# A change to a kernel

A Trainium2 kernel in raw Bass for eight cores. Each change is traced through the code before it is run; then its result is given, and at the end why.

## The inputs

From the reference program:

~~~python
D_MODEL = 1024
BATCH = 4
SEQ = 4096
DEPTH = 1
N_Q_HEADS = 8
N_KV_HEADS = 2
HEAD_DIM = 64
ATTN_WIDTH = N_Q_HEADS * HEAD_DIM
KV_WIDTH = N_KV_HEADS * HEAD_DIM
WINDOW = 128
BLOCK = 128
ROPE_DIM = HEAD_DIM // 4
ROPE_THETA = 500000.0
SSM_WIDTH = D_MODEL // 2
SSM_GROUP = 16
N_SSM_GROUPS = SSM_WIDTH // SSM_GROUP
SSM_STATE = 64
N_DIRS = 2
DT_MIN = 1e-3
DT_MAX = 1e-1
MIX_WIDTH = ATTN_WIDTH + SSM_WIDTH
IN_WIDTH = ATTN_WIDTH + 2 * KV_WIDTH + SSM_WIDTH
D_FF = 2816
CONV_WIDTH = 3
EPS = 1e-6
F32 = jnp.float32
def setup_inputs(seed: int = 0) -> dict:
    key = jax.random.key(seed)
    ks = jax.random.split(key, 24)
    G, P, C = N_SSM_GROUPS, SSM_STATE, SSM_GROUP
    nrm = lambda k, shape: jax.random.normal(k, shape, dtype=F32)
    x = nrm(ks[0], (BATCH, SEQ, D_MODEL))
    norm_mix_g = 1.0 + 0.02 * nrm(ks[1], (DEPTH, D_MODEL))
    w_in = nrm(ks[2], (DEPTH, D_MODEL, IN_WIDTH)) * D_MODEL ** -0.5
    n_idx = jnp.arange(P, dtype=F32)
    a_re = -0.5 + 0.01 * nrm(ks[3], (DEPTH, N_DIRS, G, P))
    a_im = math.pi * n_idx + 0.01 * nrm(ks[4], (DEPTH, N_DIRS, G, P))
    log_step = jax.random.uniform(ks[5], (DEPTH, N_DIRS, G), dtype=F32,
                                  minval=math.log(DT_MIN), maxval=math.log(DT_MAX))
    b_re = nrm(ks[6], (DEPTH, N_DIRS, G, P, C)) * (2.0 * C) ** -0.5
    b_im = nrm(ks[7], (DEPTH, N_DIRS, G, P, C)) * (2.0 * C) ** -0.5
    c_re = nrm(ks[8], (DEPTH, N_DIRS, G, C, P)) * P ** -0.5
    c_im = nrm(ks[9], (DEPTH, N_DIRS, G, C, P)) * P ** -0.5
    d_skip = 0.5 * nrm(ks[10], (DEPTH, G, C))
    w_glu = nrm(ks[11], (DEPTH, SSM_WIDTH, SSM_WIDTH)) * SSM_WIDTH ** -0.5
    sink = 0.5 * nrm(ks[12], (DEPTH, N_Q_HEADS))
    norm_attn_g = 1.0 + 0.02 * nrm(ks[13], (DEPTH, ATTN_WIDTH))
    norm_ssm_g = 1.0 + 0.02 * nrm(ks[14], (DEPTH, SSM_WIDTH))
    w_out = nrm(ks[15], (DEPTH, MIX_WIDTH, D_MODEL)) * MIX_WIDTH ** -0.5
    norm_ffn_g = 1.0 + 0.02 * nrm(ks[16], (DEPTH, D_MODEL))
    w_up = nrm(ks[17], (DEPTH, D_MODEL, 2 * D_FF)) * D_MODEL ** -0.5
    conv_w = nrm(ks[18], (DEPTH, CONV_WIDTH, 2 * D_FF)) * CONV_WIDTH ** -0.5
    conv_b = 0.02 * nrm(ks[19], (DEPTH, 2 * D_FF))
    w_down = nrm(ks[20], (DEPTH, D_FF, D_MODEL)) * D_FF ** -0.5
    norm_final_g = 1.0 + 0.02 * nrm(ks[21], (D_MODEL,))
    return {"x": x, "norm_mix_g": norm_mix_g, "w_in": w_in, "a_re": a_re, "a_im": a_im,
            "log_step": log_step, "b_re": b_re, "b_im": b_im, "c_re": c_re, "c_im": c_im,
            "d_skip": d_skip, "w_glu": w_glu, "sink": sink, "norm_attn_g": norm_attn_g,
            "norm_ssm_g": norm_ssm_g, "w_out": w_out, "norm_ffn_g": norm_ffn_g, "w_up": w_up,
            "conv_w": conv_w, "conv_b": conv_b, "w_down": w_down, "norm_final_g": norm_final_g}
~~~

## The kernel

This version passes the check below. Parts that the changes do not touch are left out, as marked.

~~~python
import contextlib
import numpy as np
import concourse.bass as bass
import concourse.mybir as mybir
from concourse.bass_utils import run_bass_kernel_spmd
F32 = mybir.dt.float32
BF16 = mybir.dt.bfloat16
I32 = mybir.dt.int32
ALU = mybir.AluOpType
AF = mybir.ActivationFunctionType
ADD, SUB, MUL, MIN, MAX = ALU.add, ALU.subtract, ALU.mult, ALU.min, ALU.max
D = 1024
# ... lines 13 to 17 left out
NQKV_G = 5
# ... lines 19 to 39 left out
class Area:
    def __init__(self, nc, lo_kb, hi_kb):
        self.nc, self.cur = nc, SB_BASE + int(lo_kb * 1024)
        self.hi = min(SB_END, SB_BASE + int(hi_kb * 1024))
    def alloc(self, name, shape, dt):
        nbytes = int(np.prod(shape[1:])) * (2 if dt == BF16 else 4)
        nbytes = (nbytes + 63) // 64 * 64
        assert self.cur + nbytes <= self.hi, (name, shape, self.cur, nbytes, self.hi)
        t = self.nc.alloc_sbuf_tensor_at(name, list(shape), dt, offset=self.cur)
        self.cur += nbytes
        return t
    def pair(self, name, shape, dt, n=2):
        return [self.alloc(f"{name}{i}", shape, dt) for i in range(n)]
# ... lines 53 to 59 left out
        before, self.emptied[i] = self.emptied[i], emptied_by
# ... lines 61 to 63 left out
def build_once(known):
# ... lines 65 to 70 left out
    win_d = din("w_in", [D, 1280])
    gains_d = din("gains", [1, 3584])
    gcol_d = din("gcol", [128, 12])
# ... lines 74 to 101 left out
    def semaphore(name):
        return stack.enter_context(nc.semaphore(name))
    pe_done, dve_done, act_done, pool_done = (semaphore(n) for n in ("pe_done", "dve_done", "act_done", "pool_done"))
# ... lines 105 to 115 left out
    def dve_at(*key):
        return ev.at("dve", key)
    def act_at(*key):
        return ev.at("act", key)
    def pool_at(*key):
        return ev.at("pool", key)
    fixed = Area(nc, 0, 5.5)
# ... lines 123 to 135 left out
    gcol = fixed.alloc("gcol", [128, 12], F32)
    nst = fixed.alloc("nst", [128, 3, 32], F32)
    stat = fixed.alloc("stat", [128, 128], F32)
    bbar = Area(nc, 5.5, 9.5).alloc("bbar", [128, 2, 512], F32)
    g_fin = Area(nc, 5.5, 9.5).alloc("g_fin", [128, D], F32)
    ncraw = Area(nc, 9.5, 13.5).alloc("ncraw", [128, 2, 512], F32)
    wglu_bf = Area(nc, 9.5, 13.5).alloc("wglu_bf", [128, 4, 512], BF16)
    braw = Area(nc, 13.5, 17.5).alloc("braw", [128, 2, 512], F32)
    g_ffn = Area(nc, 13.5, 17.5).alloc("g_ffn", [128, D], F32)
    g_att = Area(nc, 17.5, 19.5).alloc("g_att", [128, 512], F32)
    ysJ = Area(nc, 53.5, 87.5).alloc("ysJ", [128, 4, 8, NO], F32)
    uJ = Area(nc, 55.5, 87.5).alloc("uJ", [128, 4, 8, NA], BF16)
    prm_area = Area(nc, 196.25, 207.8)
    prm = prm_area.alloc("prm", [128, 21, 32], F32)
    (P_ARE, P_AIM, P_DT, P_ER, P_TH, P_C, P_S, P_LR, P_LI, P_T0, P_T1, P_T2, P_CR, P_CI, P_R16, P_T3,
     P_T4, P_T5, P_T6, P_T7, P_F16) = range(21)
    pri = prm_area.alloc("pri", [128, 32], I32)
    PW = prm_area.alloc("PW", [128, 2, 32, 17], F32)
    sidx = prm_area.alloc("sidx", [128, 256], F32)
    Cbf = prm_area.alloc("Cbf", [128, 2, 32, 16], BF16)
    def P(i):
# ... lines 157 to 163 stand in the diff
    cosT = pj.pair("cosT", [128, 512], F32)
    sinT = pj.pair("sinT", [128, 512], F32)
    rta = pj.alloc("rta", [128, 512], F32)
    rtb = pj.alloc("rtb", [128, 512], F32)
    qst = pj.pair("qst", [128, 4, 512], BF16)
    kst = pj.pair("kst", [128, 512], BF16)
    vst = [Area(nc, lo, lo + 2).alloc(f"vst{i}", [128, 4, 130], BF16) for i, lo in enumerate((17.5, 51.5))]
    ma = Area(nc, 19.5, 51.5)
    Mc = ma.pair("Mc", [128, 2, 4, 2, 16, 16], BF16, 4)
    sc = Area(nc, 87.5, 180.25)
    Wc = sc.pair("Wc", [128, 2, 4, 2, 16, 16], BF16) + Area(nc, 19.5, 35.5).pair("Wc2_", [128, 2, 4, 2, 16, 16], BF16)
    Ub = sc.pair("Ub", [128, 8, 512], BF16)
    WB = sc.pair("WB", [128, 4, 2, 2, 128], BF16)
    Tt = sc.pair("Tt", [128, 3, 8, 8, 16], BF16)
    Fb = sc.alloc("Fb", [128, 2, 8, 16], BF16)
    cosC = [sc.alloc("cosC0", [128, 4, NC16], F32), sc.alloc("cosC1", [128, 4, 256], F32)]
    sinC = [sc.alloc("sinC0", [128, 4, NC16], F32), sc.alloc("sinC1", [128, 4, 256], F32)]
# ... lines 181 to 189 stand in the diff
    Ew = sc.alloc("Ew", [128, 352], BF16)
    skips = sc.alloc("skips", [128, 32, 16], F32)
    dskc = sc.alloc("dskc", [128, 32], F32)
    qkv = Area(nc, 19.5, 35.5)
    kT = qkv.alloc("kT", [128, T_RP], BF16)
    vaug = qkv.alloc("vaug", [128, 18, 2, 65], BF16)
    qT = Area(nc, 35.5, 53.5).alloc("qT", [128, 4, T_EXT], BF16)
    h2T = Area(nc, 173.5, 207.8).alloc("h2T", [128, 8, T_EXT + 2], BF16)
    wout_bf = Area(nc, 87.5, 103.5).alloc("wout_bf", [128, 8, D], BF16)
    wst_ssm = Area(nc, 173.5, 190).alloc("wst_ssm", [128, 4, D], F32)
    mx = Area(nc, 103.5, 110)
    attn = mx.pair("attn", [128, 512], F32)
    mixT = mx.pair("mixT", [128, 4, 128], BF16)
    mx = Area(nc, 110, 173.5)
    ysgb = mx.alloc("ysgb", [128, 4, 8, NO], BF16)
    ys2 = mx.alloc("ys2", [128, 4, T_EXT], BF16)
    sig = mx.pair("sig", [128, 512], F32, 4)
    sqs = mx.alloc("sqs", [128, 4, 512], F32)
    PT = [mx.pair(f"PT{h}_", [128, 2, 512], BF16, 3) for h in range(2)]
    rden = mx.pair("rden", [128, 8], F32)
    bst = mx.alloc("bst", [128, 8, 17], F32)
    B_RS, B_HLS, B_SQA, B_LNA, B_RSA, B_SQF, B_LNF, B_RSF = range(8)
    mx = Area(nc, 53.5, 87.5)
    xc = mx.pair("xc", [128, D], F32, 3)
    x1 = mx.pair("x1t", [128, D], F32, 3)
    h2b = mx.pair("h2b", [128, D], BF16)
    mixed = mx.pair("mixed", [128, 512], BF16)
    actT = Area(nc, 21.5, 110).alloc("actT", [128, NPAIR, T_OWN], BF16)
    ff = Area(nc, 110, 173.5)
    wub = ff.pair("wub", [128, 8, 256], BF16, 4)
# ... lines 220 to 222 left out
    cv = [ff.pair(f"cv{i}_", [128, TW], F32) for i in range(NC)]
    NPRE = 18
    wdn = ff.pair("wdn", [128, D], BF16, NPRE)
    fd = Area(nc, 173.5, 207.8)
    wdn += fd.pair("wdnl", [128, D], BF16, NPAIR - NPRE)
    x1r = fd.pair("x1r", [128, D], F32)
    x2 = fd.pair("x2", [128, D], F32)
    yo = fd.pair("yo", [128, D], F32)
    jk = fd.alloc("jk", [128, D], BF16)
    wide = nc.alloc_psum_tensor("wide", [128, 6, 512], F32)
    psf = Banks([wide[:, i, :] for i in range(6)])
    bu_ps = [wide[:, 2 * i:2 * i + 2, :].rearrange("p b (q n) -> p (b q) n", n=256) for i in range(2)]
    pst = Banks([wide[:, i, :] for i in (4, 5)])
    ps_s = Banks([wide[:, 2 * i:2 * i + 2, :] for i in range(2)])
    psq = Banks([wide[:, i, :] for i in (4, 5)])
    psb = Banks([nc.alloc_psum_tensor(f"psb{i}", [128, 1024], BF16) for i in range(2)])
    place = {}
    const_in = semaphore("const_in")
    mask_in = semaphore("mask_in")
    u_out = semaphore("u_out")
    U_in = [semaphore(f"U_in{i}") for i in range(2)]
    Yg_out = [semaphore(f"Yg_out{i}") for i in range(NYG)]
    ys_in = semaphore("ys_in")
    w_late = semaphore("w_late")
# ... lines 247 to 253 stand in the diff
    k_out = [semaphore(f"k_out{i}") for i in range(2)]
    v_out = [semaphore(f"v_out{i}") for i in range(2)]
    qkv_in = semaphore("qkv_in")
    xc_in = [semaphore(f"xc_in{i}") for i in range(3)]
    wst_late = semaphore("wst_late")
    g_late = semaphore("g_late")
    x1_out = [semaphore(f"x1_out{i}") for i in range(3)]
    wub_in = [semaphore(f"wub_in{i}") for i in range(4)]
    wdn_in = semaphore("wdn_in")
    wdn_late = semaphore("wdn_late")
    x1r_in = [semaphore(f"x1r_in{i}") for i in range(2)]
    y_out = [semaphore(f"y_out{i}") for i in range(2)]
    N_Q_OUT = [3, 2]
    def qkv_tiles(g):
# ... lines 268 to 270 left out
    def tensor_program(pe):
# ... lines 272 to 289 left out
        def rotated(g, c):
# ... lines 291 to 294 left out
            pe.wait_ge(act_done, act_at("q", g, c))
# ... lines 296 to 298 left out
        for g in range(8):
            hT = hTs[g % 2]
            nn = qkv_tiles(g) * 128 if g < NQKV_G else 0
            if g:
                pe.wait_ge(act_done, act_at("hT", g, 0 if g <= NQKV_G else 2))
                pe.wait_ge(dve_done, dve_at("hT", g, 1 if g <= NQKV_G else 3))
            if nn:
                for c in (0, 4):
                    pf = place["q", g, c] = f_bank("dve", "rta", g, c)
                    for k in range(8):
                        if g == 0 and c == 0:
                            if k == 0:
                                pe.wait_ge(act_done, act_at("hT", 0, 2))
                                pe.wait_ge(dve_done, dve_at("hT", 0, 3))
                            if k % 2:
                                pe.wait_ge(dve_done, dve_at("w_in", k))
                            else:
                                pe.wait_ge(act_done, act_at("w_in", k))
                        ins = pe.matmul(pf[:, 0:nn], w_in_bf[:, k, c * 128:(c + 1) * 128], hT[:, k, 0:nn],
                                        start=(k == 0), stop=(k == 7))
                    ins.then_inc(pe_done, pe_up("q", g, c))
            for c in range(4):
                pf = place["u", g, c] = f_bank("act", "u", g, c)
                for k in range(8):
                    ins = pe.matmul(pf[:], w_in_bf[:, k, 768 + c * 128:896 + c * 128], hT[:, k, :], start=(k == 0),
# ... lines 324 to 329 left out
            if nn:
                for c in (1, 2, 3):
                    pf = place["q", g, c] = f_bank("act", "q", g, c)
                    for k in range(8):
                        ins = pe.matmul(pf[:, 0:nn], w_in_bf[:, k, c * 128:(c + 1) * 128], hT[:, k, 0:nn],
# ... lines 335 to 338 left out
                for j in range(qkv_tiles(g)):
                    pf = place["v", g, j] = f_bank("act", "v", g, j)
                    for k in range(8):
                        ins = pe.matmul(pf[:, 0:128], hT[:, k, j * 128:(j + 1) * 128], w_in_bf[:, k, 640:768],
# ... lines 343 to 354 left out
        def turned_weights(c):
            M = Mc[c]
            for d in range(2):
                pe.wait_ge(dve_done, dve_at("M", c, d))
                for hf in range(2):
                    pb = place["wb", c, d, hf] = b_bank("act", "wb", c, d, hf)
                    for i in range(8):
                        q, ri, sub = 2 * hf + i // 4, i // 2 % 2, i % 2
                        ins = pe.transpose(pb[:, i * 128:(i + 1) * 128], flat(M[:, d, q, ri, 8 * sub:8 * sub + 8, :]), ident[:])
                    ins.then_inc(pe_done, pe_up("wb", c, d, hf))
        def within(c):
            M, W = Mc[c], Wc[c]
            if c == 0:
                pe.wait_ge(act_done, act_at("Cbf", 1))
                pe.wait_ge(dve_done, dve_at("skips"))
            for e in range(2):
# ... lines 371 to 373 left out
                for q in range(4):
                    G = 4 * c + q
                    for ri in range(2):
                        pe.matmul(f4[:, 0, q, :], flat(M[rows, 0, q, ri, 8:16, :]), Cbf[rows, ri, G, :], start=(ri == 0),
                                  stop=(ri == 1), tile_position=at, skip_group_check=True)
                    for ri in range(2):
                        pe.matmul(f4[:, 1, q, :], flat(M[rows, 1, q, ri, 0:8, :]), Cbf[rows, ri, 16 + G, :], start=(ri == 0),
                                  stop=False, tile_position=at, skip_group_check=True)
                    for ri in range(2):
                        pe.matmul(f4[0:16, 1, q, :], M[rows, 0, q, ri, 15, :], Cbf[rows, ri, G, :], start=False,
# ... lines 384 to 387 left out
            for d in range(2):
                pe.wait_ge(dve_done, dve_at("Wc", c, d))
                near, far = (slice(8, 16), slice(0, 8)) if d == 0 else (slice(0, 8), slice(8, 16))
                for e in range(2):
                    rows, at = slice(64 * e, 64 * e + 64), (64 * e, 0)
                    pt = place["T1", c, d, e] = s_bank("act", "T1", c, d, e)
                    for q in range(4):
                        for ri in range(2):
                            ins = pe.matmul(pt[:, q * 128:(q + 1) * 128], flat(M[rows, d, q, ri, near, :]),
                                            flat(W[rows, d, q, ri, far, :]), start=(ri == 0), stop=(ri == 1), tile_position=at,
                                            skip_group_check=True)
                    ins.then_inc(pe_done, pe_up("T1", c, d, e))
            pe.wait_ge(act_done, act_at("F", c, 1))
# ... lines 401 to 411 left out
        def chunk_inputs(c, d):
            n = NC16 if d == 0 else 256
            pe.wait_ge(act_done, act_at("wb", c, d, 1))
            if d == 0:
                pe.wait_ge(U_in[c % 2], 128 * (c // 2 + 1))
            for ri in range(2):
                if c or d:
                    pe.wait_ge(dve_done, dve_at("mm", *((c, 0) if d else (c - 1, 1)), 3))
                for q in range(4):
                    for sub in range(2):
                        for e in range(2):
                            ins = pe.matmul(bu_ps[ri][64 * e:64 * e + 64, q, 0:n], WB[d][:, q, ri, sub, 64 * e:64 * e + 64],
                                            Ub[c % 2][:, 2 * q + e, sub:2 * n:2], start=(sub == 0), stop=(sub == 1),
                                            tile_position=(0, 64 * e), skip_group_check=True)
                ins.then_inc(pe_done, pe_up("bu", c, d, ri))
        def outputs(c):
            pe.wait_ge(dve_done, dve_at("P", c, 1))
            pe.wait_ge(act_done, act_at("T0", c, 1))
            U, T, W = Ub[c % 2], Tt[c % 2], Wc[c]
            for g in range(8):
# ... lines 432 to 434 left out
                          U[:, g, 0:NO].rearrange("p (n s) -> p s n", s=2), start=True, stop=False, skip_group_check=True)
                pe.matmul(py[:, NC16:NO], flat(T[:, 1, g, :, :]), U[:, g, 0:NO:2], start=False, stop=False,
                          skip_group_check=True)
                pe.matmul(py[:, 0:NC16], flat(T[:, 2, g, :, :]), U[:, g, 1:NO:2], start=False, stop=False,
                          skip_group_check=True)
                for d in range(2):
                    for sub in range(2):
                        for ri in range(2):
                            for k in range(2):
                                ins = pe.matmul(py[:, NC16 * sub:NC16 * sub + NC16], flat(W[rows, d, q, ri, 8 * sub:8 * sub + 8, :]),
                                                Pr[d][rows, 2 * ri + k, q, :], start=False,
                                                stop=(d == 1 and ri == 1 and k == 1), tile_position=at, skip_group_check=True)
                ins.then_inc(pe_done, pe_up("y", c, g))
        pe.wait_ge(act_done, act_at("u", 7, 3))
# ... lines 449 to 464 stand in the diff
            tile, before = psq.take(emptied_by)
            if before:
                pe.wait_ge(engine_done[before[0]], ev.at(before[0], before[1:]))
            return tile
        def two_banks(*emptied_by):
            tile, before = ps_s.take(emptied_by)
            if before:
                pe.wait_ge(engine_done[before[0]], ev.at(before[0], before[1:]))
            return tile
        def scores(n, kb):
            if n == 0 and kb == 0:
                pe.wait_ge(qkv_in, 16 * 21)
            if kb >= 0:
                pf = place["s", n, kb] = two_banks("act", "p", n, kb)
# ... lines 479 to 483 left out
        def values(n):
            blocks = [kb for kb in (n - 1, n, n + 1) if kb >= 0]
            pe.wait_ge(act_done, act_at("p", n, n))
# ... lines 487 to 505 left out
        def squares_summed(t):
            pe.wait_ge(act_done, act_at("sqs", t, 3))
# ... lines 508 to 520 left out
        def mixed_out(n, hf):
# ... lines 522 to 525 left out
            for k in (4, 5, 6, 7, 0, 1, 2, 3):
                if k == 0 and hf == 0:
                    pe.wait_ge(act_done, act_at("mixT", n))
# ... lines 529 to 562 left out
        pe.wait_ge(act_done, act_at("h2T", 16))
# ... lines 564 to 587 left out
    def vector_program(v):
# ... lines 589 to 595 left out
        def after(*key):
            v.wait_ge(dve_done, dve_at(*key))
        def settled():
            v.wait_ge(dve_done, ev.count["dve"])
        def tt(out, a, b, op, *key):
            v.tensor_tensor(out=out, in0=a, in1=b, op=op).then_inc(dve_done, dve_up(*key))
        def ts(out, a, s1, s2, op0, op1, *key):
            v.tensor_scalar(out=out, in0=a, scalar1=s1, scalar2=s2, op0=op0, op1=op1).then_inc(dve_done, dve_up(*key))
# ... lines 604 to 606 left out
        ts(angb[:], angb[:], ifr[:, 0:1], None, MUL, ALU.bypass, "an")
        after("an")
        v.tensor_copy(out=angi[:], in_=angb[:]).then_inc(dve_done, dve_up("an_i"))
        after("an_i")
        tt(angb[:], angb[:], angi[:], SUB, "an_r")
        v.wait_ge(act_done, act_at("dt"))
# ... lines 613 to 617 left out
        ts(P(P_T1), P(P_TH), 1.0 / TWO_PI, None, MUL, ALU.bypass, "turns")
# ... lines 619 to 623 left out
        stt(P(P_T1), P(P_T2), -TWO_PI, P(P_TH), MUL, ADD, "ang")
        settled()
        ts(P(P_T1), P(P_T1), PI, -PI, MIN, MAX, "ang2")
# ... lines 627 to 631 left out
        tt(P(P_T4), P(P_T4), P(P_T5), ADD, "lam2")
# ... lines 633 to 635 left out
        ts(P(P_T4), P(P_TH), 16.0 / TWO_PI, None, MUL, ALU.bypass, "f16")
# ... lines 637 to 641 left out
        tt(P(P_F16), P(P_T4), P(P_T5), SUB, "F16")
        v.wait_ge(act_done, act_at("an_h"))
        tt(angs[1][:], angs[1][:], angs[1][:], MUL, "an_h2")
        after("an_h2")
        ts(cosT[0][:], angs[1][:, 0:512], -2.0, 1.0, MUL, ADD, "cosT", 0)
        ts(step[:, 1:2], angs[1][:, 512:513], -2.0, 1.0, MUL, ADD, "step_c")
        v.tensor_copy(out=step[:, 0:1], in_=angs[0][:, 512:513]).then_inc(dve_done, dve_up("step_s"))
        ts(step[:, 2:3], angs[0][:, 512:513], -1.0, None, MUL, ALU.bypass, "step_n")
        v.tensor_copy(out=sinT[0][:], in_=angs[0][:, 0:512]).then_inc(dve_done, dve_up("sinT", 0))
        v.wait_ge(act_done, act_at("half_sin"))
# ... lines 652 to 654 left out
        ts(P(P_C), P(P_T2), -2.0, 1.0, MUL, ADD, "cos")
        settled()
        tt(P(P_LR), P(P_ER), P(P_C), MUL, "lr")
        settled()
        tt(P(P_LI), P(P_ER), P(P_S), MUL, "li")
# ... lines 660 to 668 left out
        ts(P(P_T0), P(P_LR), -1.0, None, ADD, ALU.bypass, "lr1")
# ... lines 670 to 674 left out
        tt(P(P_T1), P(P_T1), P(P_T2), ADD, "c3")
# ... lines 676 to 682 left out
        tt(P(P_T1), P(P_T1), P(P_T2), SUB, "c6")
# ... lines 684 to 691 left out
        for k in (1, 2, 4, 8):
            ar, ai = PW[:, 0, :, 1:k + 1], PW[:, 1, :, 1:k + 1]
            br, bi = (PW[:, ri, :, k:k + 1].to_broadcast([128, 32, k]) for ri in range(2))
            s0, s1, s2, s3 = (t[:, 0:32 * k].rearrange("p (q k) -> p q k", k=k) for t in pwt)
            settled()
            tt(s0, ar, br, MUL, "pw_a", k)
            tt(s1, ai, bi, MUL, "pw_b", k)
            tt(s2, ar, bi, MUL, "pw_c", k)
            tt(s3, ai, br, MUL, "pw_d", k)
            settled()
            tt(PW[:, 0, :, k + 1:2 * k + 1], s0, s1, SUB, "pw_r", k)
            tt(PW[:, 1, :, k + 1:2 * k + 1], s2, s3, ADD, "pw", 2 * k)
        def qkc(ap, ax):
            return ap.unsqueeze(ax).to_broadcast([128, 4, 16, 16])
        def power(ri, d, c, lo, up):
            ap = PW[:, ri, 16 * d + 4 * c:16 * d + 4 * c + 4, lo:lo + 16]
            return qkc(ap if up else ap[:, :, ::-1], 3)
        def coeff(t, ri, d, c):
# ... lines 710 to 728 stand in the diff
                if c >= 2:
                    v.wait_ge(pe_done, pe_at("T1", c - 2, 1, 1))
                lr, li = power(0, d, c, 1, d == 0), power(1, d, c, 1, d == 0)
                nr, ni = coeff(ncraw, 0, d, c), coeff(ncraw, 1, d, c)
                settled()
                tt(mk[0], ni, li, MUL, "W_a", c, d)
                tt(mk[1], nr, lr, MUL, "W_b", c, d)
                tt(mk[2], nr, li, MUL, "W_c", c, d)
                tt(mk[3], ni, lr, MUL, "W_d", c, d)
                after("W_b", c, d)
                tt(W[:, d, :, 0, :, :], mk[0], mk[1], SUB, "W_r", c, d)
                after("W_d", c, d)
                tt(W[:, d, :, 1, :, :], mk[2], mk[3], ADD, "Wc", c, d)
        def norm_group(g):
            gs = slice(4 * g, 4 * g + 4)
            v.wait_ge(act_done, act_at("rms", g))
            v.reciprocal(out=nst[:, 2, gs], in_=nst[:, 1, gs]).then_inc(dve_done, dve_up("rstd", g))
            after("rstd", g)
            for j in range(4):
                if g:
                    v.wait_ge(pe_done, pe_at("tr", g - 1, j))
                ts(hbs[j][:], xts[j][:], nst[:, 2, 4 * g + j:4 * g + j + 1], None, MUL, ALU.bypass, "hb", g, j)
        def odd_transposed(g, j):
            v.wait_ge(pe_done, pe_at("tr", g, j))
            if g >= 2:
                v.wait_ge(pe_done, pe_at(*(("v", g - 2, qkv_tiles(g - 2) - 1) if g - 2 < NQKV_G else ("u", g - 2, 3))))
            v.tensor_copy(out=hTs[g % 2][:, :, j * 128:(j + 1) * 128],
                          in_=place["tr", g, j][:].rearrange("p (k t) -> p k t", k=8)).then_inc(dve_done, dve_up("hT", g, j))
        def next_tables(g):
            cs, sn, ct, st = cosT[g % 2], sinT[g % 2], cosT[1 - g % 2], sinT[1 - g % 2]
            after("rot", g, 4)
            ts(ct[:], cs[:], step[:, 1:2], None, MUL, ALU.bypass, "ct", g)
            ts(st[:], sn[:], step[:, 1:2], None, MUL, ALU.bypass, "st", g)
            after("ct", g)
            stt(ct[:], sn[:], step[:, 2:3], ct[:], MUL, ADD, "cosT", g + 1)
            after("st", g)
            stt(st[:], cs[:], step[:, 0:1], st[:], MUL, ADD, "sinT", g + 1)
        def rotated(g, c):
            n, rows = qkv_tiles(g) * 128, slice(0, 128 if c == 0 else 32)
            out = qst[g % 2][rows, 0, 0:n] if c == 0 else kst[g % 2][rows, 0:n]
            v.wait_ge(act_done, act_at("q", g, c))
            if c == 0:
                after("sinT", g)
                if g:
                    after("rot", g - 1, 4)
            else:
                after("rot", g, 0)
            tt(rta[rows, 0:n], place["q", g, c][rows, 0:n], cosT[g % 2][rows, 0:n], MUL, "rta", g, c)
            v.wait_ge(pe_done, pe_at("r", g, c))
            tt(rtb[rows, 0:n], place["r", g, c][rows, 0:n], sinT[g % 2][rows, 0:n], MUL, "rtb", g, c)
            after("rtb", g, c)
            tt(out, rta[rows, 0:n], rtb[rows, 0:n], ADD, "rot", g, c)
        norm_group(0)
# ... lines 782 to 790 stand in the diff
        def bc(ap):
            return ap.unsqueeze(2).to_broadcast([128, 32, 16])
        t0, t1, t2, t3 = (v3(m[:].rearrange("p q n -> p (q n)")[:, 0:512]) for m in mm)
        tt(t0, v3(braw[:, 0, :]), bc(P(P_CR)), MUL, "bb_a")
        tt(t1, v3(braw[:, 1, :]), bc(P(P_CI)), MUL, "bb_b")
        tt(t2, v3(braw[:, 1, :]), bc(P(P_CR)), MUL, "bb_c")
        tt(t3, v3(braw[:, 0, :]), bc(P(P_CI)), MUL, "bb_d")
        after("bb_d")
        tt(v3(bbar[:, 0, :]), t0, t1, SUB, "bb_r")
        tt(v3(bbar[:, 1, :]), t2, t3, ADD, "bbar")
        for g in range(8):
            if g < 7:
                norm_group(g + 1)
# ... lines 804 to 816 stand in the diff
            if d == 0:
                br, bi = bu_ps[0][:, :, 0:n], bu_ps[1][:, :, 0:n]
            else:
                br, bi = bu_ps[0][:, :, ::-1], bu_ps[1][:, :, ::-1]
            m = [t[:, :, 0:n] for t in mm]
            v.wait_ge(act_done, act_at("tab", c, d))
            v.wait_ge(pe_done, pe_at("bu", c, d, 0))
            settled()
            tt(m[0], br, cs[:], MUL, "mm", c, d, 0)
            tt(m[3], br, sn[:], MUL, "mm", c, d, 1)
            v.wait_ge(pe_done, pe_at("bu", c, d, 1))
            tt(m[1], bi, sn[:], MUL, "mm", c, d, 2)
            tt(m[2], bi, cs[:], MUL, "mm", c, d, 3)
            after("mm", c, d, 2)
            tt(m[0], m[0], m[1], ADD, "wr", c, d)
            after("mm", c, d, 3)
            tt(m[2], m[2], m[3], SUB, "wi", c, d)
            for ri in range(2):
                after("wr" if ri == 0 else "wi", c, d)
                for q in range(4):
                    rho = prm[:, P_R16, 16 * d + 4 * c + q:16 * d + 4 * c + q + 1].to_broadcast([128, n])
                    v.tensor_tensor_scan(out=mm[2 * ri + 1][:, q, 0:n], data0=rho, data1=mm[2 * ri][:, q, 0:n], initial=0.0,
                                         op0=MUL, op1=ADD).then_inc(dve_done, dve_up("z", c, d, ri, q))
# ... lines 840 to 851 left out
            tt(to[2], zi, cs, MUL, "P2", c, d)
            stt(to[1], zi, -1.0, sn, MUL, MUL, "P", c, d)
        for i in range(2):
            v.wait_ge(q_out[i], 16 * N_Q_OUT[i])
            v.wait_ge(k_out[i], 16 * N_Q_OUT[i])
            v.wait_ge(v_out[i], 16 * N_Q_OUT[i])
        v.wait_ge(pe_done, pe_at("u", 7, 3))
        v.wait_ge(act_done, act_at("u", 7, 3))
        v.memset(Pr[0][:, :, :, 0:1], 0.0).then_inc(dve_done, dve_up("Pr0"))
        v.memset(skips[:], 0.0).then_inc(dve_done, dve_up("skips0"))
        v.memset(Ew[:], 0.0).then_inc(dve_done, dve_up("Ew0"))
        after("Ew0")
        v.tensor_copy(out=Ew[:, 112:240], in_=ident[:]).then_inc(dve_done, dve_up("Ew"))
        v.wait_ge(b_in, 96)
        for e in range(2):
# ... lines 867 to 876 stand in the diff
        def masked(n):
            for kb in (n - 1, n + 1):
                if kb >= 0:
                    m = msk[:, 0:128] if kb == n - 1 else msk[:, 128:256]
                    pt = PT[n % 2][kb - n + 1][:].rearrange("p g (j t) -> p (g j) t", j=4)
                    v.wait_ge(act_done, act_at("p", n, kb))
                    tt(pt, pt, m.unsqueeze(1).to_broadcast([128, 8, 128]), MUL, "p", n, kb)
        def attended(n):
            h = n % 2
            for g in range(2):
                o3 = place["o", n, g][:, 0:260].rearrange("p (j d) -> p j d", j=4)
                rd = rden[h][:, 4 * g:4 * g + 4]
                v.wait_ge(pe_done, pe_at("o", n, g))
                tt(rd, o3[:, :, 64], esink[:, 4 * g:4 * g + 4], ADD, "den", n, g)
# ... lines 891 to 900 left out
        def attn_mixed(n):
            h = n % 2
            v.wait_ge(act_done, act_at("rsa", n))
            stt(mixed[h][:], attn[h][:], bst[:, B_RSA, n:n + 1], g_att[:], MUL, MUL, "mixa", n)
        def gated(t):
            w = min(64, NO - 64 * t)
            for co in range(4):
                v.wait_ge(act_done, act_at("sig", t, co))
# ... lines 909 to 911 left out
        def residual(n):
# ... lines 913 to 917 left out
            for hf in range(2):
                v.wait_ge(pe_done, pe_at("x1", n, hf))
                cols = slice(hf * 512, (hf + 1) * 512)
                stt(x1[i][:, cols], place["x1", n, hf][:], bst[:, B_RS, n:n + 1], xc[i][:, cols], MUL, ADD, "x1", n, hf)
        def normed_residual(n):
            v.wait_ge(act_done, act_at("rsf", n))
# ... lines 924 to 929 left out
        for t in range(5):
            gated(t)
            if t == 1:
                v.wait_ge(wst_late, 16)
                for k in range(4):
                    ts(wout_bf[:, 4 + k, :], wst_ssm[:, k, :], gcol[:, k:k + 1], None, MUL, ALU.bypass, "wout", k)
# ... lines 936 to 946 left out
        for p in range(NPAIR):
            for t in range(NT):
                n = min(TW, T_OWN - t * TW)
                i = (p * NT + t) % NC
                for gv in range(2):
                    ch = gv * NPAIR + p
                    c, pf = cv[i][gv], place["up", p, t, gv]
                    v.wait_ge(act_done, act_at("tap1", p, t, gv))
                    stt(c[:, 0:n], pf[:, 0:n], cw[:, ch:ch + 1], c[:, 0:n], MUL, ADD, "tap0", p, t, gv)
                    after("tap0", p, t, gv)
                    stt(c[:, 0:n], pf[:, 2:n + 2], cw[:, 88 + ch:89 + ch], c[:, 0:n], MUL, ADD, "tap2", p, t, gv)
        def sums(n):
            h = n % 2
            v.wait_ge(x1r_in[h], 16 * (n // 2 + 1))
            if n >= 2:
                v.wait_ge(act_done, act_at("sqo", n - 2))
            for hf in range(2):
# ... lines 964 to 967 left out
                tt(x2[h][:, cols], place["dn", n, hf][:], x1r[h][:, cols], ADD, "x2", n, hf)
        def normed_sums(n):
            h = n % 2
            s = stat4(28 + n % 4)
            v.wait_ge(act_done, act_at("sqo", n))
            ts(s[:, 1:2], s[:, 0:1], 1.0 / D, EPS, MUL, ADD, "mso", n)
            v.wait_ge(act_done, act_at("rmso", n))
# ... lines 975 to 985 left out
    def scalar_program(a):
        def after(*key):
            a.wait_ge(act_done, act_at(*key))
        def act(out, in_, func, *key, **how):
            a.activation(out=out, in_=in_, func=func, **how).then_inc(act_done, act_up(*key))
# ... lines 991 to 997 left out
        act(angs[0][:], angb[:], AF.Sin, "an_s", scale=6.283185)
        act(angs[1][:], angb[:], AF.Sin, "an_h", scale=3.141592)
        a.wait_ge(dve_done, dve_at("ang2"))
        act(P(P_S), P(P_T1), AF.Sin, "sin")
        act(P(P_T2), P(P_T1), AF.Sin, "half_sin", scale=0.5)
        def squares(g):
# ... lines 1004 to 1009 left out
            act(nst[:, 1, 4 * g:4 * g + 4], nst[:, 0, 4 * g:4 * g + 4], AF.Sqrt, "rms", g, scale=1.0 / D, bias=epsc[:, 0:1])
        def even_transposed(g, j):
            a.wait_ge(pe_done, pe_at("tr", g, j))
            if g >= 2:
                a.wait_ge(pe_done, pe_at(*(("v", g - 2, qkv_tiles(g - 2) - 1) if g - 2 < NQKV_G else ("u", g - 2, 3))))
            act(hTs[g % 2][:, :, j * 128:(j + 1) * 128], place["tr", g, j][:].rearrange("p (k t) -> p k t", k=8), AF.Copy,
                "hT", g, j)
        def stored(g, c):
            nn = qkv_tiles(g) * 128
            if g >= 2 and c == 0:
                a.wait_ge(q_out[g % 2], 16 * (g // 2))
                a.wait_ge(k_out[g % 2], 16 * (g // 2))
            a.wait_ge(pe_done, pe_at("q", g, c))
            act(qst[g % 2][:, c, 0:nn] if c < 4 else kst[g % 2][:, 0:nn], place["q", g, c][:, 0:nn], AF.Copy, "q", g, c)
        squares(0)
# ... lines 1025 to 1032 stand in the diff
                stored(g, 0)
                stored(g, 4)
            for c in range(4):
                a.wait_ge(pe_done, pe_at("u", g, c))
                act(uJ[:, c, :, g * 64:(g + 1) * 64], place["u", g, c][:].rearrange("p (n j) -> p j n", j=8), AF.Copy,
                    "u", g, c)
                if g >= NQKV_G and g < 7 and c in (0, 2):
                    even_transposed(g + 1, c)
            if g < NQKV_G:
                stored(g, 1)
                even_transposed(g + 1, 2)
                stored(g, 2)
                stored(g, 3)
                even_transposed(g + 1, 0)
                if g == 0:
# ... lines 1048 to 1050 left out
                for j in range(qkv_tiles(g)):
                    a.wait_ge(pe_done, pe_at("v", g, j))
                    act(vst[g % 2][:, j, :].rearrange("p (g d) -> p g d", g=2)[:, :, 0:64],
                        place["v", g, j][:, 0:128].rearrange("p (g d) -> p g d", g=2), AF.Copy, "v", g, j)
            if g < 6:
                squares(g + 2)
        def turns(c, d):
# ... lines 1058 to 1060 left out
            for q in range(4):
                at = 16 * d + 4 * c + q
                act(ang[:, q, 0:n], sidx[:, 0:n], AF.Copy, "turns_a", c, d, q, scale=prm[:, P_F16, at:at + 1])
            after("turns_a", c, d, 3)
            act(angn[:, :, 0:n], ang[:, :, 0:n], AF.Copy, "turns_i", c, d)
            after("turns_i", c, d)
            act(angf[:, :, 0:n], angn[:, :, 0:n], AF.Copy, "turns", c, d)
        def table(c, d):
# ... lines 1069 to 1072 left out
            act(sinC[d][:], ang[:, :, 0:n], AF.Sin, "tab_s", c, d, scale=6.283185)
            act(cosC[d][:], ang[:, :, 0:n], AF.Sin, "tab_h", c, d, scale=3.141592)
# ... lines 1075 to 1077 left out
            act(cosC[d][:], cosC[d][:], AF.Identity, "tab", c, d, scale=-2.0, bias=onec[:, 0:1])
        def to_states(c, d):
            if c:
                a.wait_ge(pe_done, pe_at("bu", c - 1, d, 1))
            for hf in range(2):
                a.wait_ge(pe_done, pe_at("wb", c, d, hf))
                act(WB[d][:, 2 * hf:2 * hf + 2, :, :, :].rearrange("p q r s x -> p (q r s x)"), place["wb", c, d, hf][:], AF.Copy,
                    "wb", c, d, hf)
        def within(c):
            if c:
                a.wait_ge(pe_done, pe_at("T0", c - 1, 1))
            for e in range(2):
                a.wait_ge(pe_done, pe_at("F", c, e))
                act(Fb[:, :, e:8:2, :], place["F", c, e][:, 0:128].rearrange("p (w g x) -> p w g x", w=2, g=4), AF.Copy,
# ... lines 1092 to 1095 left out
            for d in range(2):
                for e in range(2):
                    a.wait_ge(pe_done, pe_at("T1", c, d, e))
                    act(T[:, 1 + d, e:8:2, :, :].rearrange("p g i x -> p g (i x)"),
                        place["T1", c, d, e][:].rearrange("p (g x) -> p g x", g=4), AF.Copy, "T1", c, d, e)
            for hf in range(2):
                a.wait_ge(pe_done, pe_at("T0", c, hf))
                act(T[:, 0, :, 4 * hf:4 * hf + 4, :].rearrange("p g i x -> p i g x"),
                    place["T0", c, hf][:].rearrange("p (i g x) -> p i g x", i=4, g=8), AF.Copy, "T0", c, hf)
# ... lines 1105 to 1110 left out
        act(Cbf[:, 0, :, :].rearrange("p q c -> p (q c)"), ncraw[:, 0, :], AF.Copy, "Cbf", 0, scale=-1.0)
        act(Cbf[:, 1, :, :].rearrange("p q c -> p (q c)"), ncraw[:, 1, :], AF.Copy, "Cbf", 1)
# ... lines 1113 to 1115 left out
        to_states(0, 0)
        to_states(0, 1)
        within(0)
        table(0, 1)
        for c in range(4):
            if c < 3:
                turns(c + 1, 0)
                to_states(c + 1, 0)
                table(c + 1, 0)
                turns(c + 1, 1)
                to_states(c + 1, 1)
# ... lines 1127 to 1136 left out
        def weights(n, kb):
            if kb >= 0:
# ... lines 1139 to 1141 left out
                act(PT[n % 2][kb - n + 1][:], place["s", n, kb], AF.Exp, "p", n, kb, scale=0.125)
        def power_of(out, in_, key, n, scale, bias=None):
            act(bst[:, out - 1, n:n + 1], in_, AF.Ln, key, "ln", n, scale=scale, bias=epsc[:, 0:1])
            after(key, "ln", n)
            if bias is None:
                act(bst[:, out, n:n + 1], bst[:, out - 1, n:n + 1], AF.Exp, key, n, scale=-0.5)
            else:
                act(bst[:, out, n:n + 1], bst[:, out - 1, n:n + 1], AF.Exp, key, n, scale=-0.5, bias=bias)
# ... lines 1150 to 1163 left out
        def mixed_transposed(n):
# ... lines 1165 to 1167 left out
            act(mixT[n % 2][:], place["mT", n][:, 0:512].rearrange("p (k t) -> p k t", k=4), AF.Copy, "mixT", n)
# ... lines 1169 to 1178 left out
        def normed_transposed(n):
# ... lines 1180 to 1182 left out
            act(h2T[:, :, n * 128 + 2:n * 128 + 130], place["h2", n][:].rearrange("p (k t) -> p k t", k=8), AF.Copy, "h2T", n)
# ... lines 1184 to 1191 left out
        act(bst[:, B_LNA, :], place["ssq"], AF.Ln, "ln_s", scale=1.0 / 512, bias=epsc[:, 0:1])
        after("ln_s")
        act(bst[:, B_HLS, :], bst[:, B_LNA, :], AF.Copy, "hls", scale=0.5)
        act(bst[:, B_RS, :], bst[:, B_LNA, :], AF.Exp, "rs", scale=-0.5)
# ... lines 1196 to 1215 left out
        for p in range(NPAIR):
            for t in range(NT):
# ... lines 1218 to 1221 left out
                for gv in range(2):
                    ch = gv * NPAIR + p
                    a.wait_ge(pe_done, pe_at("up", p, t, gv))
                    act(cv[k % NC][gv][:, 0:n], place["up", p, t, gv][:, 1:n + 1], AF.Identity, "tap1", p, t, gv,
                        scale=cw[:, 44 + ch:45 + ch], bias=cb[:, ch:ch + 1])
# ... lines 1227 to 1238 left out
    def gpsimd_program(g):
        for i in range(2):
            g.memset(vst[i][:], 1.0).then_inc(pool_done, pool_up("vst", i))
        for gr in range(NQKV_G):
# ... lines 1243 to 1247 left out
            g.wait_ge(act_done, act_at("v", gr, n - 1))
# ... lines 1249 to 1257 left out
        def fraction(c, d):
            n = NC16 if d == 0 else 256
            g.wait_ge(act_done, act_at("turns", c, d))
            g.tensor_tensor(out=ang[:, :, 0:n], in0=ang[:, :, 0:n], in1=angf[:, :, 0:n], op=SUB).then_inc(
# ... lines 1262 to 1274 left out
        g.wait_ge(act_done, act_at("Cbf", 1))
# ... lines 1276 to 1296 left out
        g.wait_ge(act_done, act_at("rsf", 16))
# ... lines 1298 to 1300 left out
        for p in range(NPAIR):
            for t in range(NT):
# ... lines 1303 to 1310 left out
                g.wait_ge(act_done, act_at("silu", p, t))
# ... lines 1312 to 1317 left out
    def sync_program(s):
        s.dma_start(out=angb[:], in_=pos_d.partition_broadcast(128)).then_inc(pos_in, 16)
        for out, src in ((ident_f, ident_d), (rmat_f, rmat_d), (ifr, ifr_d), (cw, cw_d), (cb, cb_d), (gcol, gcol_d)):
            s.dma_start(out=out[:], in_=src[:, :]).then_inc(const_in, 16)
        s.dma_start(out=esink[:], in_=sink_d.partition_broadcast(128)).then_inc(const_in, 16)
        s.dma_start(out=msk_f[:], in_=msk_d[:, :]).then_inc(mask_in, 16)
        s.dma_start(out=P(P_ARE), in_=are_d[:, :]).then_inc(param_in, 16)
        s.dma_start(out=P(P_AIM), in_=aim_d[:, :]).then_inc(param_in, 16)
        s.dma_start(out=P(P_DT), in_=ls_d[:, :]).then_inc(param_in, 16)
        s.dma_start(out=sidx[:], in_=sidx_d.partition_broadcast(128)).then_inc(param_in, 16)
        def load_x(gr):
            for j in range(4):
                t = gr * 4 + j
                if gr:
                    s.wait_ge(dve_done, dve_at("hb", gr - 1, j))
# ... lines 1333 to 1344 stand in the diff
        s.dma_start(out=ncraw[:, 1, :], in_=cim_d[:, :]).then_inc(b_in, 16)
        for gr in range(1, 8):
            load_x(gr)
        def store_u(g0, g1):
            s.wait_ge(act_done, act_at("u", g1 - 1, 3))
            for c in range(4):
                s.dma_start(out=us_d[c * 128:(c + 1) * 128, :, 64 * g0:64 * g1], in_=uJ[:, c, :, 64 * g0:64 * g1]).then_inc(
                    u_out, 16)
        def load_u(c):
            for j in range(8):
                s.dma_start(out=Ub[c % 2][16 * j:16 * j + 16, :, :],
                            in_=us_d[c * 128:(c + 1) * 128, j, :].rearrange("(g c) n -> c g n", c=16)).then_inc(U_in[c % 2], 16)
        store_u(0, 5)
        for i in range(2):
            s.wait_ge(q_out[i], 16 * N_Q_OUT[i])
# ... lines 1360 to 1373 left out
        for c in range(4):
            if c == 1:
                s.wait_ge(dve_done, dve_at("bbar"))
                s.dma_start(out=g_ffn[:], in_=gains_d[:, G_FFN:G_FFN + D].partition_broadcast(128)).then_inc(gains_in, 16)
                s.dma_start(out=g_att[:], in_=gains_d[:, G_ATT:G_ATT + 512].partition_broadcast(128)).then_inc(gains_in, 16)
            if c == 3:
# ... lines 1380 to 1388 left out
                s.wait_ge(dve_done, dve_at("M", 3, 1))
                s.dma_start(out=g_fin[:], in_=gains_d[:, G_FIN:G_FIN + D].partition_broadcast(128)).then_inc(g_late, 16)
            for g in range(8):
                s.wait_ge(act_done, act_at("gelu", c, g))
# ... lines 1393 to 1402 left out
        s.wait_ge(act_done, act_at("gelu", 3, 7))
# ... lines 1404 to 1450 left out
def _prep_inputs(inp, dbg=False):
    f = lambda a: np.ascontiguousarray(np.asarray(a, dtype=np.float32))
    x = f(inp["x"])
    w_in = f(inp["w_in"][0])
    heads = np.arange(640).reshape(10, 64)
    qk = np.concatenate([heads[:8, :16].ravel(), heads[:8, 16:].ravel(), heads[8:, :16].ravel(), heads[8:, 16:].ravel()])
    w_in_r = np.ascontiguousarray(np.concatenate([w_in[:, qk], w_in[:, 640:]], axis=1))
# ... lines 1458 to 1465 left out
    shared = dict(
        w_in=w_in_r, gains=np.ascontiguousarray(gains),
        gcol=np.ascontiguousarray(np.concatenate([f(inp["norm_ssm_g"][0]).reshape(4, 128),
# ... lines 1469 to 1514 left out
~~~

## The check

Each version is built for the chip and then run in the instruction-level simulator with its race detector on. The run must end, and the outputs must be finite and agree with the reference within bounds. A version can fail by a data race, a semaphore race, a deadlock, NaN or inf, wrong values, a read of memory that it has not written, or a refusal by the build. The simulator fills memory that was never written with NaN and refuses most reads of bytes that still belong to an earlier tile.

## Change 1, to the kernel above

~~~diff
--- before.py
+++ after.py
@@ -157,7 +157,7 @@
         return prm[:, i, :]
     pj = Area(nc, 87.5, 180.25)
     w_in_bf = pj.alloc("w_in_bf", [128, 8, 1280], BF16)
-    wst = pj.pair("wst", [128, 1280], F32)
+    wst = pj.pair("wst", [128, 1280], F32) + Area(nc, 180.25, 190.25).pair("wst_", [128, 1280], F32)
     xts = pj.pair("xt", [128, D], F32, 4)
     hbs = pj.pair("hb", [128, D], BF16, 4)
     hTs = pj.pair("hT", [128, 8, 512], BF16)
@@ -181,9 +181,10 @@
     ang = sc.alloc("ang", [128, 4, 256], F32)
     angn = sc.alloc("angn", [128, 4, 256], I32)
     angf = angn[:].bitcast(F32)
-    angb = Area(nc, 180.25, 188).alloc("angb", [128, 513], F32)
-    angi = Area(nc, 184.25, 190).alloc("angi", [128, 513], I32)
-    angs = Area(nc, 188.25, 196).pair("angs", [128, 513], F32)
+    an_area = Area(nc, 35.5, 51.5)
+    angb = an_area.alloc("angb", [128, 513], F32)
+    angi = an_area.alloc("angi", [128, 513], I32)
+    angs = an_area.pair("angs", [128, 513], F32)
     mm = Area(nc, 180.25, 196.25).pair("mm", [128, 4, 256], F32, 4)
     Pr = sc.pair("Pr", [128, 4, 4, NC16], BF16)
     Yg = sc.pair("Yg", [128, NO], F32, NYG)
@@ -247,7 +248,7 @@
     gains_in = semaphore("gains_in")
     param_in = semaphore("param_in")
     b_in = semaphore("b_in")
-    wst_in = [semaphore(f"wst_in{i}") for i in range(2)]
+    wst_in = [semaphore(f"wst_in{i}") for i in range(4)]
     pos_in = semaphore("pos_in")
     xt_in = [semaphore(f"xt_in{i}") for i in range(4)]
     q_out = [semaphore(f"q_out{i}") for i in range(2)]
@@ -449,16 +450,16 @@
         pe.wait_ge(dve_done, dve_at("rtb", 4, 4))
         turned_weights(0)
         chunk_inputs(0, 0)
+        chunk_inputs(0, 1)
         within(0)
-        chunk_inputs(0, 1)
         for c in range(4):
             if c < 3:
                 turned_weights(c + 1)
                 chunk_inputs(c + 1, 0)
             outputs(c)
             if c < 3:
+                chunk_inputs(c + 1, 1)
                 within(c + 1)
-                chunk_inputs(c + 1, 1)
         ps_s.left([("dve", "mm", 3, 1, 3)] * 2)
         psq.left([("act", "gelu", 3, 6), ("act", "gelu", 3, 7)])
         def q_bank(*emptied_by):
@@ -710,19 +711,15 @@
             at = 256 * d + 64 * c
             return qkc(t[:, ri, at:at + 64].rearrange("p (q c) -> p q c", c=16), 2)
         mk = [m[:].rearrange("p q (k c) -> p q k c", c=16) for m in mm]
-        def to_states(c, d):
-            M = Mc[c]
+        def to_states(c, d, ri):
             lr, li = power(0, d, c, 0, d == 1), power(1, d, c, 0, d == 1)
-            br, bi = coeff(bbar, 0, d, c), coeff(bbar, 1, d, c)
+            br, bi = coeff(bbar, ri, d, c), coeff(bbar, 1 - ri, d, c)
+            ta, tb = mk[2 * ri], mk[2 * ri + 1]
             settled()
-            tt(mk[0], lr, br, MUL, "M_a", c, d)
-            tt(mk[1], li, bi, MUL, "M_b", c, d)
-            tt(mk[2], lr, bi, MUL, "M_c", c, d)
-            tt(mk[3], li, br, MUL, "M_d", c, d)
-            after("M_b", c, d)
-            tt(M[:, d, :, 0, :, :], mk[0], mk[1], SUB, "M_r", c, d)
-            after("M_d", c, d)
-            tt(M[:, d, :, 1, :, :], mk[2], mk[3], ADD, "M", c, d)
+            tt(ta, lr, br, MUL, "M_a", c, d, ri)
+            tt(tb, li, bi, MUL, "M_b", c, d, ri)
+            after("M_b", c, d, ri)
+            tt(Mc[c][:, d, :, ri, :, :], ta, tb, ADD if ri else SUB, *(("M", c, d) if ri else ("M_r", c, d)))
         def from_states(c):
             for d in range(2):
                 W = Wc[c]
@@ -782,9 +779,11 @@
         odd_transposed(0, 1)
         odd_transposed(0, 3)
         for kc in (1, 3, 5, 7):
-            v.wait_ge(wst_in[1], 16 * (kc // 2 + 1))
-            ts(w_in_bf[:, kc, :], wst[1][:], gcol[:, 4 + kc:5 + kc], None, MUL, ALU.bypass, "w_in", kc)
+            v.wait_ge(wst_in[kc % 4], 16 * (kc // 4 + 1))
+            ts(w_in_bf[:, kc, :], wst[kc % 4][:], gcol[:, 4 + kc:5 + kc], None, MUL, ALU.bypass, "w_in", kc)
         v.wait_ge(b_in, 64)
+        v.wait_ge(act_done, act_at("w_in", 6))
+        after("w_in", 7)
         ts(ncraw[:], ncraw[:], -1.0, None, MUL, ALU.bypass, "ncraw")
         def v3(ap):
             return ap.rearrange("p (a c) -> p a c", c=16)
@@ -804,13 +803,13 @@
             if g < NQKV_G:
                 rotated(g, 0)
                 rotated(g, 4)
+            to_states(g // 2, g % 2, 0)
+            if g < 7:
+                for j in (3, 1) if g < NQKV_G else (1, 3):
+                    odd_transposed(g + 1, j)
             if g + 1 < NQKV_G:
                 next_tables(g)
-            to_states(g // 2, g % 2)
-            if g < 7:
-                odd = (3, 1) if g < NQKV_G else (1, 3)
-                for j in odd:
-                    odd_transposed(g + 1, j)
+            to_states(g // 2, g % 2, 1)
         def chunk_scan(c, d):
             n = NC16 if d == 0 else 256
             cs, sn = cosC[d], sinC[d]
@@ -867,10 +866,9 @@
             rows = slice(64 * e, 64 * e + 16)
             tt(skips[rows, :, :], ident_f[rows, rows].unsqueeze(1).to_broadcast([16, 32, 16]),
                dskc[rows, :].unsqueeze(2).to_broadcast([16, 32, 16]), MUL, *(("skips",) if e else ("skips", 0)))
+        from_states(0)
         for c in range(4):
             chunk_scan(c, 0)
-            if c == 0:
-                from_states(0)
             chunk_scan(c, 1)
             if c < 3:
                 from_states(c + 1)
@@ -1025,8 +1023,8 @@
         even_transposed(0, 0)
         even_transposed(0, 2)
         for kc in (0, 2, 4, 6):
-            a.wait_ge(wst_in[0], 16 * (kc // 2 + 1))
-            act(w_in_bf[:, kc, :], wst[0][:], AF.Copy, "w_in", kc, scale=gcol[:, 4 + kc:5 + kc])
+            a.wait_ge(wst_in[kc % 4], 16 * (kc // 4 + 1))
+            act(w_in_bf[:, kc, :], wst[kc % 4][:], AF.Copy, "w_in", kc, scale=gcol[:, 4 + kc:5 + kc])
         squares(1)
         for g in range(8):
             if g < NQKV_G:
@@ -1333,12 +1331,12 @@
                 s.dma_start(out=xts[j][:], in_=x_d[t * 128:(t + 1) * 128, :]).then_inc(xt_in[j], 16)
         load_x(0)
         for kc in range(8):
-            if kc >= 2:
+            if kc >= 4:
                 if kc % 2:
-                    s.wait_ge(dve_done, dve_at("w_in", kc - 2))
+                    s.wait_ge(dve_done, dve_at("w_in", kc - 4))
                 else:
-                    s.wait_ge(act_done, act_at("w_in", kc - 2))
-            s.dma_start(out=wst[kc % 2][:], in_=win_d[kc * 128:(kc + 1) * 128, :]).then_inc(wst_in[kc % 2], 16)
+                    s.wait_ge(act_done, act_at("w_in", kc - 4))
+            s.dma_start(out=wst[kc % 4][:], in_=win_d[kc * 128:(kc + 1) * 128, :]).then_inc(wst_in[kc % 4], 16)
         s.dma_start(out=braw[:, 0, :], in_=bre_d[:, :]).then_inc(b_in, 16)
         s.dma_start(out=braw[:, 1, :], in_=bim_d[:, :]).then_inc(b_in, 16)
         s.dma_start(out=ncraw[:, 0, :], in_=cre_d[:, :]).then_inc(b_in, 16)
~~~

### Trace

1. The diff, hunk by hunk.
 - `wst` gets two more [128, 1280] F32 tiles in `Area(nc, 180.25, 190.25)`.
 - `angb`, `angi`, `angs` move from 180.25..196 to `Area(nc, 35.5, 51.5)`.
 - `wst_in` grows from 2 to 4 semaphores.
 - PE: `chunk_inputs(.., 1)` goes before `within(..)`, for c=0 and in the loop.
 - DVE `to_states` is split by `ri`, over `mk[2*ri]` and `mk[2*ri+1]`.
 - DVE `w_in` loop indexes by 4; two waits are added before `ncraw`.
 - DVE group loop: `to_states` half, `odd_transposed`, `next_tables`, `to_states` half.
 - DVE `from_states(0)` moves ahead of `chunk_scan(0, 0)`.
 - ACT `w_in` loop and SP loads use `kc % 4` and distance 4.

2. Space. Each new `wst_` tile is 1280*4 = 5120 B, already a multiple of 64. Two are 10240 B; 180.25..190.25 KiB is 10240 B, so the assert `<=` holds exactly. The angle tiles are 513*4 = 2052, padded to 2112; four are 8448 B, ending at 43.75, within 51.5. Names `wst_0`, `wst_1` do not repeat `wst0`, `wst1`.

3. Staging counts. SP sends kc=0..3 without a wait, each to its own tile and semaphore. kc=4 waits `act_at("w_in", 0)`, kc=5 `dve_at("w_in", 1)`, kc=7 `dve_at("w_in", 3)`. Consumers wait 16*(kc//4+1): 16 for kc 0..3, 32 for 4..7. Parity is kept: ACT takes `wst[0]`, `wst[2]`; DVE takes `wst[1]`, `wst[3]`. Each semaphore has one DMA in flight, because the second is issued only after the consumer of the first completed. This meets the Trainium skill's DMA rule of one semaphore per in-flight slot. PE's waits on `w_in` keys by k are unchanged. Closed.

4. `wst_` against `mm`. `wst[2]` is 180.25..185.25 and `wst[3]` 185.25..190.25; `mm` tiles are 4 KiB each from 180.25, so `mm[0..2]` overlap. Is an `mm` write possible while the stage is live? The first printed DVE writes to `mm` are `bb_a`..`bb_d`. Before them stand `v.wait_ge(act_done, act_at("w_in", 6))` and `after("w_in", 7)`. kc=6 is the last user of `wst[2]`, kc=7 of `wst[3]`, and each consumer waited for its DMA. Both reads and both DMA writes are therefore complete. Those waits close it for printed uses.

5. Earlier scratch. The power loop writes `for t in pwt`, and it precedes `norm_group(0)`, so it can overlap the loads of kc=2 and 3, which nothing delays after `load_x(0)`. Where is `pwt`? Its definition is in left-out lines. It is indexed `t[:, 0:32 * k]` as a flat tile, whereas `mm` is rank 3 and is flattened by an explicit rearrange where `t0..t3` are made; that does not place it. No printed line puts it in 180.25..190.25, so no fault follows, though the question stays open.

6. Angle tiles in 35.5..43.75. `Mc` tiles are 2*4*2*16*16*2 = 8192 B: `Mc[2]` is 35.5..43.5 and `Mc[3]` 43.5..51.5, so both overlap. First write to `Mc[2]` is at g=4. ACT's reads of `angb` end at `an_h`, and DVE waits `act_at("an_h")` before it goes on. DVE's own reads (`cosT`, `step_c`, `sinT`) are followed by `settled()` in `to_states`. ACT's writes of `angs` are covered by the same `an_h` wait. `vst` lies at 17.5 and 51.5, `uJ` from 55.5, `qT` is for the later attention phase. Closed.

7. `to_states` arithmetic. ri=0: `br = bbar[0]`, `bi = bbar[1]`, lr*br - li*bi, as before. ri=1: the names swap, giving lr*b_im + li*b_re with ADD, equal to the old `M_c + M_d`. `after("M_b", c, d, ri)` stands on the later of the two DVE products; DVE is strict FIFO in the Trainium skill, with the semaphore counted at completion, so `M_a` is covered. Key `("M", c, d)` remains the last write of the tile, and `M_r` comes earlier in the same count, so PE's `dve_at("M", c, d)` covers both halves. Each call begins with `settled()`, which covers reuse of `mk`.

8. Group loop order. At g=0: `norm_group(1)`, rotations, M half, odd transposes of group 1, `next_tables(0)`, other half. `odd_transposed(1, j)` needs PE `tr`, which needs `hb` from `norm_group(1)`, already issued. Does anything that PE needs for `tr` come from `next_tables`? Its outputs are read only by `rotated(g + 1, ..)`, which waits `after("sinT", g)`; `cosT` is earlier in that order. At g=3 the last tables are made for g=4; at g=7 no transpose remains and M(3,1) still finishes. No cycle here.

9. `from_states(0)` first. It writes `Wc[0]` at 87.5..95.5, over `w_in_bf` (20480 B from 87.5). The last PE read of that weight is group 7's u matmul, and DVE already waited `pe_at("u", 7, 3)`. No PE wait is needed inside it for c=0. `mk` reuse against `chunk_scan(0, 0)` is held by the `settled()` before `mm`. `ncraw` was negated by DVE itself long before.

10. PE swap at c=0. `chunk_inputs(0, 1)` waits `act_at("wb", 0, 1, 1)` and `dve_at("mm", 0, 0, 3)`. ACT does `to_states(0, 0)` and `to_states(0, 1)` before `within(0)`, so `wb` needs only `turned_weights(0)`, already issued. DVE's `mm(0, 0, 3)` needs `bu(0, 0, 1)` and `tab(0, 0)`; the printed ACT tail has only `table(0, 1)` after `within(0)`, so `tab(0, 0)` belongs to earlier left-out lines. Then PE `within(0)` runs with `Wc(0, ..)` already made, ACT drains it, `table(0, 1)` follows and `chunk_scan(0, 1)` proceeds. Had `from_states(0)` stayed after the scan this would also order, so no loop.

11. PE swap in the loop, c=0: `chunk_inputs(1, 0)`, `outputs(0)`, `chunk_inputs(1, 1)`, `within(1)`. The second input batch needs `mm(1, 0, 3)`, which needs `tab(1, 0)`; ACT prints `table(c + 1, 0)` and `to_states(c + 1, 1)` ahead of the left-out remainder. DVE reaches `chunk_scan(1, 0)` after `from_states(1)`, which has no PE wait. `from_states(3)` waits `T1(1, 1, 1)`, and PE runs `within(1)` before `chunk_inputs(2, 0)`'s successors, while DVE asks for it only after `chunk_scan(2, 1)`. At c=3 neither call occurs.

12. PSUM. `bu_ps` is banks 0..3; the small pool `pst` is banks 4 and 5. The swapped calls leave the order of `take` on rotating pools untouched, since `chunk_inputs` takes none. Each `ri` batch waits the previous scan's `mm` 3, the last reader, before writing. `WB[d]` is rewritten only after `bu(c-1, d, 1)`. `Ub[c % 2]` is read earlier than before relative to `within`, and before `outputs` of the same c. Closed.

13. Forecast. No certain fault is found. The riskiest new access is the staging tiles over `mm`, closed for the `bb_a`..`bb_d` products by `act_at("w_in", 6)` and `after("w_in", 7)`. The remaining doubt is the unseen `pwt` placement, a data race if it lay in `mm`. A pass is expected.

Verdict before the run: it passes the check (chance of passing: 80 in 100).

### Result

The version passed the check. It also gave the right result on a Trainium2 chip.

## Why change 1 passed

A near version failed with a data race:

~~~text
RaceCondition: Single-core race (core 0)
WRITE(mm0_125) without proper synchronization with prior op READ(wst_0_76) which is Activation instruction #18, but this WRITE is only synchronized with Activation instructions through #16.
Prior Instruction I-9420 : ACT Activation out=[dt.bfloat16@w_in_bf_73_set+7680:[[10240, 128], [1, 1280]]] in=[dt.float32@wst_0_76_set:[[1280, 128], [1, 1280]], 0, dt.float32@gcol_56_set+10:[[12, 128], [1, 1]], 0] func=ActivationFunctionType.Copy  update:S[act_done]++1
[cut]
~~~

From that version to this one:

~~~diff
--- before.py
+++ after.py
@@ -783,4 +783,6 @@
             ts(w_in_bf[:, kc, :], wst[kc % 4][:], gcol[:, 4 + kc:5 + kc], None, MUL, ALU.bypass, "w_in", kc)
         v.wait_ge(b_in, 64)
+        v.wait_ge(act_done, act_at("w_in", 6))
+        after("w_in", 7)
         ts(ncraw[:], ncraw[:], -1.0, None, MUL, ALU.bypass, "ncraw")
         def v3(ap):
~~~

The place most easily broken is the overlap of the new staging tiles with the scan scratch. `Area(nc, 180.25, 190.25).pair("wst_", ...)` puts `wst[2]` at 180.25 to 185.25 and `wst[3]` at 185.25 to 190.25, while `mm` starts at 180.25 with 4 KiB tiles. DVE's `bb_a` to `bb_d` write `mm` through `t0..t3`, and ACT reads `wst[2]` at kc 2 and 6.

`v.wait_ge(act_done, act_at("w_in", 6))` orders those writes behind ACT's last read of `wst[2]`. `after("w_in", 7)` does the same for DVE's own last read of `wst[3]`; DVE's other waits do not name these reads. ACT's reads are in queue order, so the kc=6 count also covers kc=2.

The near version lacks exactly these two lines. Its message names WRITE(`mm0_125`) against READ(`wst_0_76`) by Activation instruction #18, an activation with `w_in_bf` offset 7680 and `gcol` offset 10. 7680 is 6*1280 and 10 is 4+6, so it is kc=6. The write was synchronized only through Activation #16. The rule, that two accesses on different engines to the same bytes, at least one of them a write, need a wait or a barrier between them, comes from the message and the Trainium skill's independent engines.

The trace in hindsight. The forecast was right. Step 4 decided it. No printed message contradicts a step. Step 8 is wrong in two details: `rotated(g + 1, 0)` waits for `sinT` of g + 1, the key that `next_tables(g)` signals, not of g, and the tables are read not only by `rotated(g + 1, ..)` but also by `next_tables(g + 1)`. Its conclusion stands, because both readers come later on DVE and PE's `tr` needs neither. Step 11 holds, though one phrase is loose: `within(1)` is issued in loop trip c=0, before `chunk_inputs(2, 0)` itself and not only before its successors, so the `T1(1, 1, 1)` wait of `from_states(3)` is met. Step 5's `pwt` doubt rested on left-out lines; the pass settles it for the simulator, and the chip run adds only that the result was right there. Step 10's `tab(0, 0)` also rested on left-out lines; the pass settles that no deadlock follows. Numbers recount: 10240 B for the two tiles, 2112 padded per angle tile, 8448 B for four.

To carry over. When staging tiles are placed over scratch of another phase, check that the first writer of the scratch waits for the last reader of every overlapped tile, on each engine that reads one.
